# A change to a kernel

A Trainium2 kernel in raw Bass. Each change is traced through the code before it is run; then its result is given, and at the end why.

## The inputs

From the reference program:

~~~python
D_MODEL = 1024
BATCH = 1
SEQ = 512
DEPTH = 1
MEM_LEN = 256
MIX_WIDTH = D_MODEL
HGRN_WIDTH = MIX_WIDTH // 2
MLSTM_WIDTH = MIX_WIDTH - HGRN_WIDTH
HGRN_HEADS = 4
HGRN_HEAD_DIM = HGRN_WIDTH // HGRN_HEADS
MLSTM_HEADS = 4
MLSTM_HEAD_DIM = MLSTM_WIDTH // MLSTM_HEADS
CONV_WIDTH = 5
XATTN_HEADS = 4
XATTN_HEAD_DIM = D_MODEL // XATTN_HEADS
D_FF = 4 * D_MODEL
CHUNK = 64
NORM_EPS = 1e-6
MLSTM_FGATE_BIAS = 3.0
IN_SPLITS = (HGRN_WIDTH, HGRN_WIDTH, HGRN_WIDTH, HGRN_WIDTH, HGRN_WIDTH,
             MLSTM_WIDTH, MLSTM_WIDTH, MLSTM_WIDTH, MLSTM_WIDTH,
             MLSTM_HEADS, MLSTM_HEADS, MLSTM_HEADS, MLSTM_HEADS)
D_IN = 5 * HGRN_WIDTH + 4 * MLSTM_WIDTH + 4 * MLSTM_HEADS
ATT_HEADS = 8
ATT_KV_HEADS = 2
ATT_HEAD_DIM = 64
ATT_GROUP = ATT_HEADS // ATT_KV_HEADS
ATT_Q_DIM = ATT_HEADS * ATT_HEAD_DIM
ATT_KV_DIM = ATT_KV_HEADS * ATT_HEAD_DIM
WINDOW = 128
ATT_BLOCK = 128
ROPE_DIM = ATT_HEAD_DIM // 4
ROPE_THETA = 500000.0
GLA_HEADS = 4
EPS = 1e-6
def setup_inputs(seed=0):
    out = dict(first_inputs(seed))
    for name, value in second_inputs(seed + 1).items():
        if name != "x":
            out[name + "_2"] = value
    return out
def setup_inputs(seed=0):
    import zlib
    import numpy as np
    out = dict(_drawn_inputs(seed))
    spreads = {}
    factors = {'norm_xattn': 7.923,
     'norm_mem': 4.104,
     'mlstm_conv_b': 5.558,
     'attn_sink_2': 57.519,
     'norm_ple_2': 3.007}
    for name, (base, spread) in spreads.items():
        noise = np.random.default_rng([zlib.crc32(name.encode()), seed]).standard_normal(out[name].shape)
        drawn = base * np.exp(spread * noise) if base else spread * noise
        out[name] = __import__('jax').numpy.asarray(drawn.astype(out[name].dtype))
    for name, factor in factors.items():
        out[name] = (out[name] * factor).astype(out[name].dtype)
    return out
~~~

## The kernel

This version passes the check below. Parts that the changes do not touch are left out, as marked.

~~~python
from contextlib import ExitStack
from itertools import chain
import numpy as np
import concourse.bass as bass
from concourse import mybir
ALU = mybir.AluOpType
ACT = mybir.ActivationFunctionType
F32 = mybir.dt.float32
F32R = mybir.dt.float32r
I32 = mybir.dt.int32
AX = mybir.AxisListType
P = 128
S = 512
D = 1024
ST = S // P
KT = D // P
# ... lines 17 to 35 left out
STAGES = [("norm_mix", KT), ("proj_h", 20), ("gz", 1), ("hgrn", HG_OPS, LEFT), ("proj_m", 16, RIGHT),
# ... lines 37 to 41 left out
          ("norm_mix2", KT), ("proj_a", 8), ("z", 1), ("turn_qk", 6, LEFT), ("attn", 8 * 8, LEFT), ("proj_g", 8, RIGHT),
          ("proj_v", 8, RIGHT), ("alpha", 8, LEFT), ("gatt", 8, RIGHT), ("yatt", 8), ("gla", GLA_OPS, LEFT),
          ("proj_r", 8 + 8, RIGHT), ("turn_gla", KT, LEFT),
# ... lines 45 to 47 left out
COLUMNS = ((("norm_mix", "norm_mix", 0, 8), ("norm_xattn", "norm_xattn", 0, 8), ("norm_mem", "norm_mem", 0, 8), ("norm_mlp", "norm_mlp", 0, 8),
            ("norm_mix_2", "norm_mix_2", 0, 8), ("norm_ffn_2", "norm_ffn_2", 0, 8), ("norm_ple_2", "norm_ple_2", 0, 8),
            ("b_qf", "b_in", 0, 12), ("b_mqk", "b_in", 2560, 8), ("conv_w", "mlstm_conv_w", 0, 40), ("conv_b", "mlstm_conv_b", 0, 8)),
           (("mix_g", "hgrn_norm", 0, 4), ("mix_g2", "mlstm_norm", 0, 4), ("gla_g", "gla_norm_2", 0, 8),
            ("bias_f", "gla_gate_bias_fwd_2", 0, 4), ("bias_b", "gla_gate_bias_bwd_2", 0, 4)))
BASE, BANK, USE = {}, [], []
_uses = [0] * 8
for _name, _count, *_where in STAGES:
    BASE[_name] = len(BANK)
    _where = _where[0] if _where else tuple(range(8))
    for _i in range(_count):
        BANK.append(_where[_i % len(_where)])
        USE.append(_uses[BANK[-1]])
        _uses[BANK[-1]] += 1
def program(nc, A, out):
    ctx = ExitStack()
    with ctx:
        build(nc, ctx, A, out)
def build(nc, ctx, A, out):
    def sb(name, shape, dt=F32):
        return ctx.enter_context(nc.sbuf_tensor(name, shape, dt))
    x_keep = nc.dram_tensor("x_keep", (S, D), F32, kind="Internal").ap()
    p_keep = nc.dram_tensor("p_keep", (P, 8 * 512), F32, kind="Internal").ap()
    def sem(name):
        return ctx.enter_context(nc.semaphore(name))
    arena_at = -(-nc.sbuf_base // 32) * 32
    arena = sb("arena", [P, ARENA])
    arena_r = nc.alloc_sbuf_tensor_at("arena_r", [P, ARENA], F32R, offset=arena_at)
    X = sb("X", [P, ST, D])
    shared_at = -(-nc.sbuf_base // 32) * 32
    shared = sb("shared", [P, 4 * PANEL])
# ... lines 79 to 81 left out
    ident = sb("ident", [P, P])
    ones = sb("ones", [P, S])
    chunk_mask = sb("chunk_mask", [P, 4 * CW])
    levels_m = sb("levels_m", [P, 2, len(LEVELS), 64])
    tri = sb("tri", [P, 3, P])
# ... lines 87 to 92 stand in the diff
    class Area:
        def __init__(self, at=0, of=None):
            self.at, self.of = at, arena if of is None else of
        def take(self, *dims):
            n = int(np.prod(dims))
            a = self.of[:, self.at:self.at + n]
            self.at += n
            assert self.at <= ARENA, self.at
            if len(dims) == 1:
                return a
            names = "abcdef"[:len(dims)]
            return a.rearrange(f"p ({' '.join(names)}) -> p {' '.join(names)}", **dict(zip(names, dims)))
    bank_full = [sem(f"bank_full{i}") for i in range(8)]
# ... lines 106 to 112 stand in the diff
            sems[name] = sem(name)
        return sems[name]
# ... lines 115 to 120 left out
    def bank_written(eng, n):
        eng.wait_ge(bank_full[BANK[n]], USE[n] + 1)
    def bank_take(eng, n):
        bank_written(eng, n)
# ... lines 125 to 127 left out
    def bank_done(eng, n):
        eng.wait_ge(bank_free[BANK[n]], USE[n] + 1)
    def release_own(eng, ins, n):
        bank_release(ins, n)
        bank_done(eng, n)
    class Chain:
        def __init__(self, eng, name):
            self.eng, self.sem, self.n = eng, sem(name), 0
        def __call__(self, ins):
            self.n += 1
# ... lines 138 to 152 stand in the diff
    part_used = sem("part_used")
    def add(w, c0, n, base, groups=4, k0=0, kt=KT, closes=True, split=True):
        nonlocal own_signals, split_count
        count = min(4, kt)
        kp = kt // count
        first = len(parts)
        for q in range(count):
            last = closes and q == count - 1
            src = w[0, (k0 + q * kp) * P:(k0 + (q + 1) * kp) * P, c0:c0 + n].rearrange("(k p) n -> p k n", p=P)
# ... lines 162 to 165 left out
            parts.append(dict(src=src, kp=kp, n=n, k0=q * kp, split=split_count if split else 0,
                              bank=base + groups - 1 if last else None, signal=own_signals))
        panels.append(dict(parts=range(first, len(parts)), base=base, groups=groups, closes=closes))
    def stage(name, w, cols, base=None, **kw):
        PB[name] = len(panels)
        for i, c0 in enumerate(cols):
            add(w, c0, 512, (BASE[name] if base is None else base) + 4 * i, **kw)
    W1, W2 = A["w_in"], A["w_in_2"]
    stage("proj_h", W1, range(0, 2560, 512))
    stage("proj_m", W1, range(2560, 4608, 512))
    PB["xk"] = len(panels)
    for i in range(2):
        add(A["w_xkv"], 512 * i, 512, BASE["xk%d" % i])
    PB["xv"] = len(panels)
    for i in range(2):
        add(A["w_xkv"], D + 512 * i, 512, BASE["xv"] + 2 * i, groups=MT_)
    stage("out1", A["w_out"], (0, 512))
    stage("xqkv", A["w_xq"], (0, 512))
    stage("xout", A["w_xo"], (0, 512))
    for half in range(2):
        stage("up%d" % half, A["w_up"], range(2048 * half, 2048 * half + 2048, 512))
        PB["down%d" % half] = len(panels)
        for i in range(2):
            for k in range(2):
                add(A["w_down"], i * 512, 512, BASE["down%d" % half] + 4 * i, k0=(2 * half + k) * KT, closes=k == 1)
    PB["proj_a"] = len(panels)
    add(W2, 0, 512, BASE["proj_a"])
    add(W2, 512, 256, BASE["proj_a"] + 4)
    stage("proj_g", W2, (768, 1280))
    stage("proj_v", W2, (1792, 2304))
    stage("gatt", W2, (3872, 4384))
    PB["yatt"] = len(panels)
    add(A["w_branch_attn_2"], 0, D, BASE["yatt"], groups=8, kt=4)
    stage("proj_r", W2, (4896, 5408, 2816, 3328))
    stage("ygla", A["w_branch_gla_2"], (0, 512))
    PB["out2"] = len(panels)
    add(A["w_out_2"], 0, 512, BASE["out2a"])
    add(A["w_out_2"], 512, 512, BASE["out2b"])
    late = len(parts)
    stage("ple_gate", A["w_ple_gate_2"], (0, 512))
# ... lines 206 to 210 left out
    def part_done(eng, p):
        if parts[p]["bank"] is not None:
            bank_written(eng, parts[p]["bank"])
        else:
            eng.wait_ge(part_used, parts[p]["signal"])
# ... lines 216 to 220 left out
    COL = {}
    for which in range(2):
        at = 0
        for name, _, _, count in COLUMNS[which]:
# ... lines 225 to 227 left out
        which, c = COL[name]
# ... lines 229 to 232 left out
    sink = small[:, 96:104]
    pos_f = small[:, 104:108]
    sm_a, sm_b, sm_c, sm_d = (small[:, 112 + 16 * i:128 + 16 * i] for i in range(4))
    pos_i = small[:, 180:184].bitcast(I32)
    invf = small[:, 184:192]
# ... lines 238 to 259 left out
    WG = Area(vm_at).take(KT, P)
# ... lines 261 to 286 left out
    def first_act(act):
        act.wait_ge(S_("consts"), 1)
        act.activation(small[:, 19:20], eps_, ACT.Sqrt)
        for j in range(ST + 1):
            if j < ST:
                act.wait_ge(S_("x_in%d" % j), 16)
                act.activation(XS[:, j, :], X[:, j, :], ACT.Square, scale=1.0 / 32.0, accum_out=mean8[:, 0, 0, j:j + 1]).then_inc(S_("first_sq"), 1)
# ... lines 294 to 319 left out
    eight = lambda name: range(BASE[name], BASE[name] + 8)
    def fused_act(act, tag, added, gain, dst, base, whole=False):
# ... lines 322 to 330 left out
        for i in range(2):
            act.activation(half(XS, ST - 1, i), half(X, ST - 1, i), ACT.Copy, scale=inv[:, 0, ST - 1:ST]).then_inc(S_("fused_xa"), 1)
# ... lines 333 to 339 left out
    def fused_dve(dve, link, tag, added, gain, dst, base, whole=False):
# ... lines 341 to 366 left out
    def final_mix_act(act, added):
# ... lines 368 to 379 left out
        for i in range(2):
            act.activation(half(XS, ST - 1, i), half(XS, ST - 1, i), ACT.Copy, scale=inv[:, 1, ST - 1:ST]).then_inc(S_("fused_xa"), 1)
        for d in range(KT):
            evac_hi(act, BASE["norm_mix2"] + d, XTS[:, 0, d, :], par("norm_mix_2", d))
    def final_mix_dve(dve, link, added):
        dve.wait_ge(S_("nf_in"), 16)
        for i in range(2):
            for j in range(ST):
# ... lines 388 to 390 left out
                dve.tensor_tensor(half(XS, j, i), half(X, j, i), bc[:, i * 512:(i + 1) * 512], ALU.mult).then_inc(S_("xg"), 1)
# ... lines 392 to 413 left out
    class Hidden:
        def __init__(self, first):
            self.first = first
    def product(pe, w, x, fm, toks=S, cn=512, ready=None):
        for _ in product_steps(pe, w, x, fm, toks, cn, ready):
            pass
    def product_steps(pe, w, x, fm, toks=S, cn=512, ready=None):
        panel = panels[w]
        for p in panel["parts"]:
# ... lines 423 to 436 left out
            for g in range(panel["groups"]):
# ... lines 438 to 440 left out
                for kk in range(part["kp"]):
                    k = part["k0"] + kk
                    for a, b in pairs:
# ... lines 444 to 446 left out
                        else:
                            j, c0 = g % ST, g // ST * 512
# ... lines 449 to 461 left out
    def split_parts_of(pool, link, name, count=None, skip=0, takes_over=False):
        todo = [p for w in range(PB[name], next_stage(name)) for p in panels[w]["parts"] if parts[p]["split"]]
        if takes_over:
            pool.wait_ge(S_("w_split"), parts[todo[skip]]["split"] - 1)
        for p in todo[skip:None if count is None else skip + count]:
            pool.wait_ge(raw_full[p % 4], 16 * (p // 4 + 1))
            s_ = parts[p]["split"]
            if s_ > 2:
                part_done(pool, split_parts[s_ - 3])
            hi, lo = split_slot(p)
            link(pool.tensor_tensor(hi, raw(p), small[:, 18:19].to_broadcast([P, hi.shape[1]]), ALU.add))
            pool.tensor_tensor(lo, raw(p), hi.bitcast(F32), ALU.subtract).then_inc(S_("w_split"), 1)
            split_turn[0] += 1
# ... lines 475 to 500 left out
        for _ in range(count):
            next(steps, None)
    def gates_product(pe, w, bank, n, count):
        pe.wait_ge(S_("gates_split"), count)
# ... lines 505 to 509 left out
    def evac_hi(act, n, dst, gain=1.0, toks=S):
        bank = bank_take(act, n)
        act.activation(dst, bank[:, 0:toks], ACT.Copy, scale=gain).then_inc(S_("x_hi"), 1)
# ... lines 513 to 606 left out
    def hg_act(act):
        hi, done = [2], [0]
        def keys_of(m):
# ... lines 610 to 612 left out
            act.activation(HK, NLK[:, d, :, c * C:(c + 1) * C], ACT.Exp, scale=-1.0).then_inc(S_("h_k"), 1)
# ... lines 614 to 619 left out
        for m in range(2 * ST):
            d, i, c = chunk_of(m)
            cv = hg_view(CH, d, c)
            for l, b in enumerate(LEVELS):
# ... lines 624 to 628 left out
                act.activation(k, k, ACT.Exp, scale=-1.0 if d == 0 else 1.0).then_inc(S_("h_e"), 1)
# ... lines 630 to 781 left out
        for _ in steps:
# ... lines 783 to 832 left out
    def mix_turn(pe, n0, d0, count=4):
# ... lines 834 to 843 left out
    def conv_silu(act, part):
# ... lines 845 to 849 left out
        act.drain().then_inc(S_("conv"), 4)
    def conv_taps(dve, link, part):
# ... lines 852 to 858 left out
        dve.sem_inc(S_("conv_y"), 4)
# ... lines 860 to 865 left out
    def mix_act(act, link, hi):
# ... lines 867 to 870 left out
        act.dma_start(MEMX, A["mem"].rearrange("a (j p) d -> p (a j) d", p=P)).then_inc(S_("mem_in"), 16)
# ... lines 872 to 893 left out
        act.activation(RE[0:64, :], RE[0:64, :], ACT.Exp, scale=-1.0).then_inc(S_("rows"), 1)
# ... lines 895 to 897 left out
        act.drain().then_inc(S_("cols"), 1)
# ... lines 899 to 909 left out
        act.dma_start(X[:, :, :], A["x"].rearrange("a (j p) d -> p (a j) d", p=P)).then_inc(S_("x_again"), 16)
# ... lines 911 to 951 left out
    def mix_dve(dve, link):
# ... lines 953 to 961 left out
        dve.sem_inc(S_("r_a"), 1)
# ... lines 963 to 982 left out
        dve.sem_inc(S_("mt"), 1)
# ... lines 984 to 1007 left out
        for h in range(H):
            if h:
                bank_written(dve, cell_out(h - 1, ST - 1))
            for s in range(ST):
                weigh(h, s)
            for d in range(2):
                dve.sem_inc(bank_free[BANK[spread(h, d)]], 1)
# ... lines 1015 to 1056 left out
    ZW = Area(0).take(KT, P)
    ZWS = Area(KT * P, arena_r).take(2, KT, P)
    ZT = Area(3 * KT * P).take(S)
    UP = Area(3 * KT * P + S).take(S)
# ... lines 1061 to 1073 left out
    SCO = a.take(2, ST, 384)
    PRO = a.take(3, ST, 384)
# ... lines 1076 to 1084 stand in the diff
    cg_at = sco_at + KT * S
    a = Area(cg_at + 2 * H * ST * CW)
    MID, NMID, END = (a.take(2, H, ST) for _ in range(3))
    a = Area(gla_at)
    QE, KE, KF = (a.take(H, C) for _ in range(3))
    QF, AT_, KDT_ = ([a.take(H, C) for _ in range(2)] for _ in range(3))
    GST = a.take(H, 256)
    SQD = [a.take(256) for _ in range(2)] + [levels_m.rearrange("p d l x -> p (d l x)")[:, 256 * i:256 * i + 256] for i in range(2)]
    GR = [bc[:, :].rearrange("p (j x) -> p j x", j=ST), Area(ST * D).take(ST, 512)]
# ... lines 1094 to 1104 left out
    XG = [a.take(KT, P) for _ in range(2)]
    OH = [a.take(ST, 2, CAP) for _ in range(2)]
    AOH = [a.take(2, S) for _ in range(2)]
# ... lines 1108 to 1112 left out
    ring = [a.take(XPANEL) for _ in range(6)]
    ring += [shared[:, i * XPANEL:(i + 1) * XPANEL] for i in (2, 3, 0, 1, 4, 5, 6, 7)]
    assert len(ring) == RING
# ... lines 1116 to 1120 left out
    PS_ = [arena[:, hg_at + 512 * i:hg_at + 512 * i + 512] for i in range(6)] + [bc[:, 512 * i:512 * i + 512] for i in range(2)]
# ... lines 1122 to 1133 left out
    NH = 8
    att_pairs = [(n, kb) for n in range(ST) for kb in (n - 1, n, n + 1) if 0 <= kb < ST]
    att_order = []
    for h in range(NH + 2):
        if h < NH:
            att_order += [("score", h, n) for n in range(ST)]
        if h >= 2:
            att_order += [("turn", h - 2, i) for i in range(3)] + [("out", h - 2, 0)]
    att_bank = {x: BASE["attn"] + i for i, x in enumerate(att_order)}
    rope_steps = 8
    att_steps = [rope_steps + (56 * (k + 1) + 63) // 64 for k in range(len(att_order))]
    def att_evacuate(act, done, k):
        while done[0] < 16 and 16 * (done[0] // 4) + 12 + done[0] % 4 < (att_steps[k - 1] if k else rope_steps):
            i = done[0]
            n = (BASE["proj_g"] if i < 8 else BASE["proj_v"] - 8) + i
            bank = bank_take(act, n)
            if i < 4:
                ins = act.activation(GQ[:, i, :], bank[:, :], ACT.Copy, scale=128 ** -0.5)
# ... lines 1152 to 1188 left out
    def attn_act(act):
        done, place = [0], {x: k for k, x in enumerate(att_order)}
        for h in range(NH + 2):
            if h < NH:
# ... lines 1193 to 1199 left out
                act.activation(att_cell(sm_d, h), att_cell(sm_b, h), ACT.Exp, bias=sink[:, h:h + 1]).then_inc(S_("aexp"), 1)
# ... lines 1201 to 1213 left out
    def attn_dve(dve, link):
        dve.memset(SCO[:, :, 0, 0:P], NEG)
        link(dve.memset(SCO[:, :, ST - 1, 2 * P:3 * P], NEG))
        for h in range(NH + 3):
# ... lines 1218 to 1223 left out
            if h < NH:
# ... lines 1225 to 1234 left out
                dve.tensor_scalar(att_cell(sm_b, h), att_cell(sm_a, h), sink[:, h:h + 1], -1.0, ALU.max, ALU.mult).then_inc(S_("amax"), 1)
# ... lines 1236 to 1304 left out
    def gla_act(act, link):
# ... lines 1306 to 1357 left out
        act.drain().then_inc(S_("gr"), 1)
# ... lines 1359 to 1444 left out
    def expert_load(sp, q):
        e, c, w, i = q % 2, q // 2 % 4, q // 8 % 3, q // 24
        src = A[("w_exp_gate_2", "w_exp_up_2", "w_exp_down_2")[w]][0, 2 * i + e, 2 * c * P:(2 * c + 2) * P, :]
        if q >= RING:
            sp.wait_ge(S_("x_used"), (q - RING) // 2 + 1)
        sp.dma_start(ring[q % RING].rearrange("p (k n) -> p k n", k=2), src.rearrange("(k p) n -> p k n", p=P)).then_inc(panels_full[q // 2 % (RING // 2)], 16)
    def expert_product(pe, name, w, i):
        banks_ = [bank_claim(pe, x_bank[name, i, h]) for h in range(2)]
        for c in range(4):
# ... lines 1454 to 1468 left out
            else:
                ins.then_inc(bank_full[BANK[x_bank[name, i, 1]]], 1)
                pe.drain().then_inc(S_("x_used"), 1)
# ... lines 1472 to 1515 left out
    def expert_act(act, i):
        for h in range(2):
# ... lines 1518 to 1521 left out
            act.sem_inc(bank_free[BANK[n]], 1)
# ... lines 1523 to 1530 left out
    def expert_choice(dve, i):
# ... lines 1532 to 1534 left out
        dve.tensor_tensor(OH[i % 2], iota[:, :].unsqueeze(1).unsqueeze(1).to_broadcast(cells),
                          SLOT[:, :, 2 * i:2 * i + 2].unsqueeze(3).to_broadcast(cells), ALU.is_equal).then_inc(S_("oh"), 1)
        dve.wait_ge(S_("oh"), i + 1)
        dve.tensor_tensor(AOH[i % 2][:, 0].rearrange("p (j e c) -> p j e c", j=ST, e=2), OH[i % 2],
                          AFF[:, :, 2 * i:2 * i + 2].unsqueeze(3).to_broadcast(cells), ALU.mult).then_inc(S_("aoh"), 1)
    def expert_gathered(dve, i):
        if i == PAIRS:
            return
        which, c0 = COL["norm_ffn_2"]
        for half in range(2):
            n = x_bank["x", i, half]
            bank = bank_take(dve, n)
            gain = PT[:, which, c0 + 4 * half:c0 + 4 * half + 4].unsqueeze(2).to_broadcast([P, 4, P])
# ... lines 1548 to 1551 left out
    def expert_dve(dve, i):
# ... lines 1553 to 1555 left out
        for h in range(2):
# ... lines 1557 to 1562 left out
            dve.sem_inc(bank_free[BANK[n]], 1)
# ... lines 1564 to 1569 left out
    def ple_evacuate(act, g):
        bank = bank_take(act, ple[g])
# ... lines 1572 to 1578 stand in the diff
        def rest(name, skip=2):
            split_parts_of(pool, link, name, skip=skip)
        def split_gates(w, parts_):
            shape = list(parts_.shape)[2:]
            w = w.rearrange("p (j r) n -> p j (r n)", j=shape[0])
            link(pool.tensor_tensor(parts_[:, 0], w, small[:, 18:19].unsqueeze(2).to_broadcast([P] + shape), ALU.add))
            pool.tensor_tensor(parts_[:, 1], w, parts_[:, 0].bitcast(F32), ALU.subtract).then_inc(S_("gates_split"), 1)
        pool.memset(small[:, :], 0.0).then_inc(S_("zeroed"), 1)
        link(pool.memset(ident[:, :], 0.0))
# ... lines 1588 to 1604 stand in the diff
        pool.memset(tri[:, :, :], 1.0)
        link(pool.memset(band[:, :, :], 0.0))
        split_lo(pool, link, "proj_h", lo_at, 5)
        for i, (bs, st, cmul) in enumerate(((0, 1, -1), (-1, -1, 1), (0, -1, 1))):
# ... lines 1609 to 1617 left out
        for d in range(2):
            for l, b in enumerate(LEVELS):
# ... lines 1620 to 1622 left out
                link(pool.affine_select(out=m, in_=m, compare_op=ALU.is_ge, fill=0.0, base=-lo,
                                        pattern=[[-2 * b, 64 // b], [0, b]], channel_multiplier=1))
# ... lines 1625 to 1631 stand in the diff
        mix_pool(pool, link)
        rest("out1", 0)
        bank_written(pool, cell_out(H - 1, ST - 1))
# ... lines 1635 to 1673 stand in the diff
        n = BASE["gz"]
        gates_product(pe, WGS, bank_claim(pe, n), n, 1)
# ... lines 1676 to 1712 left out
        fused_pe(pe, "n5", BASE["norm_mix2"])
        turned_mix2 = range(BASE["norm_mix2"], BASE["norm_mix2"] + KT)
        product(pe, PB["proj_a"], XB, fm=False, ready=turned_mix2)
# ... lines 1716 to 1722 stand in the diff
        for i in range(6):
            n = BASE["turn_qk"] + i
            bank = bank_claim(pe, n)
            for j in range(ST):
                src = (AQ[:, j, 2 * i:2 * i + 2, :].rearrange("p h x -> p (h x)") if i < 4
# ... lines 1728 to 1736 stand in the diff
            r = slice(32 * (i // 4), 32 * (i // 4) + 16)
            bank = bank_claim(pe, n)
            bank_ready(pe.matmul(bank[:, :], UP[r, (i % 4) * P:(i % 4 + 1) * P], ZT[r, :], start=True, stop=True), n)
            run_steps(steps, 1)
        for _ in steps:
# ... lines 1742 to 1748 stand in the diff
        gla_turn(pe, 0)
        for _ in steps:
            pass
        gla_turn(pe, 1)
        for i in range(2):
            product(pe, PB["ygla"] + i, [GTS[:, b] for b in range(2)], fm=True, ready=eight("turn_gla"))
        product(pe, PB["out2"], XB, fm=False, ready=eight("ygla"))
# ... lines 1756 to 1799 left out
        fused_pe(pe, "n7", BASE["norm_ple"])
        for i in range(2):
# ... lines 1802 to 1812 stand in the diff
            bank_release(act.activation(QH[:, h, :], bank[:, :], ACT.Silu, bias=par("b_qf", h)), n)
        for d in range(2):
# ... lines 1815 to 1821 left out
            link(act.activation(t, t, ACT.Exp, scale=-1.0))
# ... lines 1823 to 1831 left out
        fused_act(act, "n2", eight("out1"), "norm_xattn", XTS, BASE["norm_x"])
# ... lines 1833 to 1836 left out
        def powers(h):
            for i in range(ST * h, ST * h + ST):
                n = BASE["xscore"] + i
                act.wait_ge(S_("xmax"), i + 1)
                bank_release(act.activation(XPA[:, i // ST, i % ST, :], banks[BANK[n]][:, 0:MEM], ACT.Exp, bias=sm_b[:, i:i + 1], scale=256 ** -0.5,
                                            accum_out=sm_c[:, i:i + 1]), n)
        def turned_powers(h):
            for k in range(MT_):
                n = BASE["xturn"] + 2 * h + k
                bank = bank_take(act, n)
                if h >= 2:
                    bank_written(act, BASE["xpv"] + 2 * (h - 2) + 1)
# ... lines 1849 to 1864 left out
        fused_act(act, "n4", eight("xout"), "norm_mlp", XTS, BASE["norm_mlp"])
        for half_ in range(2):
            for f in range(16):
                n = BASE["up%d" % half_] + f
                bank_done(act, n)
# ... lines 1870 to 1890 stand in the diff
                bank_done(act, BASE["alpha"] + 4 * d + i)
            if d:
                act.wait_ge(S_("gt_used"), 1)
            link(act.activation(GT, CG[:, d].rearrange("p h c x -> p (h c) x")[:, :, 1:CW], ACT.Abs))
            link(act.activation(GT, GT, ACT.Exp, scale=-1.0))
            act.activation(GT, GT, ACT.Ln, bias=1.0).then_inc(S_("ln_g"), 1)
        for i in range(8):
# ... lines 1898 to 1904 stand in the diff
        for i in range(8):
            n = BASE["ygla"] + i
            act.wait_ge(S_("y_sum"), i + 1)
            act.activation(XTS[:, 0, i, :], banks[BANK[n]][:, :], ACT.Copy).then_inc(S_("y_hi"), 1)
        act.dma_start(X[:, :, :], x_keep.rearrange("(j p) d -> p j d", p=P)).then_inc(S_("x_back"), 16)
        act.dma_start(PIN[:, :, :], A["p_2"][0].rearrange("a (j p) d -> p (a j) d", p=P)).then_inc(S_("p_in"), 16)
        act.dma_start(WP[:, :, :], A["w_ple_2"][0].rearrange("(k p) n -> p k n", p=P)).then_inc(S_("wp_in"), 16)
        act.dma_start(WR[:, :, :], A["w_router_2"][0].rearrange("(k p) n -> p k n", p=P)).then_inc(S_("wr_in"), 16)
        act.dma_start(bc[:, D:2 * D], A["norm_final_2"].partition_broadcast(P)).then_inc(S_("gain_in"), 16)
# ... lines 1914 to 1924 left out
        act.drain().then_inc(S_("p_out"), 1)
        act.wait_ge(S_("p_out"), 1)
        act.dma_start(p_keep[:, 0:6 * 512], arena[:, hg_at:hg_at + 6 * 512]).then_inc(S_("p_kept"), 16)
        act.dma_start(p_keep[:, 6 * 512:8 * 512], bc[:, 0:D]).then_inc(S_("p_kept"), 16)
# ... lines 1929 to 1932 left out
        for i in range(2):
# ... lines 1934 to 1939 left out
            for j in range(ST):
                act.wait_ge(S_("x_ple"), i * ST + j + 1)
                last = act.activation(SQF[:, i, j, :], half(X, j, i), ACT.Square, scale=1.0 / 32.0, accum_out=mean8[:, 0, i, j:j + 1])
# ... lines 1943 to 1945 left out
        act.wait_ge(S_("end_r"), 1)
        for j in range(2):
# ... lines 1948 to 1954 stand in the diff
        dve.memset(eps_, EPS).then_inc(S_("consts"), 1)
# ... lines 1956 to 1961 stand in the diff
            bank_release(dve.tensor_scalar(CH[:, d, h, :, 1:CW], bank[:, :].rearrange("p (c x) -> p c x", x=C), par("b_qf", 4 + i), None, ALU.add), n)
        dve.wait_ge(S_("chunk_mask"), 1)
# ... lines 1964 to 1973 left out
        dve.sem_inc(S_("cum_h"), 1)
        dve.wait_ge(S_("bc_in"), 64)
        for j in range(ST):
            n = BASE["proj_h"] + 12 + j
            bank = bank_take(dve, n)
            bank_release(dve.tensor_tensor(VH[:, j, :], bank[:, :], bc[:, 0:512], ALU.add), n)
        for j in range(ST):
            n = BASE["proj_h"] + 16 + j
            bank = bank_take(dve, n)
            bank_release(dve.tensor_tensor(GATE[:, j, 0:512], bank[:, :], bc[:, 512:1024], ALU.add), n)
# ... lines 1984 to 1992 left out
        fused_dve(dve, link, "n2", eight("out1"), "norm_xattn", XTS, BASE["norm_x"])
        def shares(h):
# ... lines 1995 to 1997 left out
            dve.tensor_tensor(XPA[:, h], XPA[:, h], sm_d[:, c].unsqueeze(2).to_broadcast([P, ST, MEM]), ALU.mult).then_inc(S_("xprob"), 1)
# ... lines 1999 to 2009 left out
        fused_dve(dve, link, "n4", eight("xout"), "norm_mlp", XTS, BASE["norm_mlp"])
        for half_ in range(2):
# ... lines 2012 to 2025 left out
            if half_ == 0:
                add_dve(dve, eight("down0"))
        final_mix_dve(dve, link, BASE["down1"])
        for j in range(ST):
            n = BASE["proj_a"] + j
            bank = bank_take(dve, n)
            bank_release(dve.tensor_copy(AQ[:, j].rearrange("p h x -> p (h x)"), bank[:, :]), n)
        for j in range(ST):
# ... lines 2034 to 2059 stand in the diff
            dve.tensor_tensor(r[2], t2, cs, ALU.mult)
            link(dve.tensor_tensor(r[3], t1, sn, ALU.mult))
            dve.tensor_tensor(t1, r[0], r[1], ALU.subtract)
            link(dve.tensor_tensor(t2, r[2], r[3], ALU.add))
        ks = AKV[:, :, 0:128].rearrange("p j (g x) -> p j g x", g=2)
# ... lines 2065 to 2073 stand in the diff
            bank = bank_take(dve, n)
            bank_release(dve.tensor_scalar(CG[:, i // 4, i % 4, :, 1:CW], bank[:, :].rearrange("p (c x) -> p c x", x=C),
                                           par("bias_f" if i < 4 else "bias_b", i % 4), None, ALU.add), n)
        for d in range(2):
# ... lines 2078 to 2080 left out
            dve.sem_inc(S_("gt_used"), 1)
# ... lines 2082 to 2089 left out
        dve.tensor_tensor(OTS[:, 1], OT, OTS[:, 0].bitcast(F32), ALU.subtract).then_inc(S_("ots"), 1)
        for i in range(8):
            n = BASE["yatt"] + i
# ... lines 2093 to 2099 stand in the diff
            if i < 8:
                bank = bank_take(dve, BASE["ygla"] + i)
# ... lines 2102 to 2113 left out
        release_own(dve, dve.tensor_tensor(AFF[:, :, :], logits, sm_a[:, 0:ST].unsqueeze(2).to_broadcast([P, ST, NE]), ALU.subtract), n)
        dve.sem_inc(S_("rmax"), 1)
# ... lines 2116 to 2118 left out
        dve.tensor_tensor(AFF[:, :, :], AFF[:, :, :], sm_c[:, 0:ST].unsqueeze(2).to_broadcast([P, ST, NE]), ALU.mult).then_inc(S_("aff"), 1)
# ... lines 2120 to 2137 left out
        gain = bc[:, D:2 * D]
# ... lines 2139 to 2161 left out
    def _(sp):
        x = A["x"].rearrange("a (j p) d -> p (a j) d", p=P)
        for j in range(ST):
            sp.dma_start(X[:, j, :], x[:, j, :]).then_inc(S_("x_in%d" % j), 16)
        sp.dma_start(PT[:, :, :], A["columns"].rearrange("p (w n) -> p w n", w=2)).then_inc(S_("cols_in"), 16)
        def load(p):
            if p >= 4:
                if parts[p - 4]["split"]:
                    sp.wait_ge(S_("w_split"), parts[p - 4]["split"])
                else:
# ... lines 2172 to 2178 stand in the diff
            if q == 6:
                bank_written(sp, out2[7])
            if q == 8:
                bank_written(sp, BASE["router"])
            expert_load(sp, q)
        sp.wait_ge(S_("x_used"), x_panel(PAIRS - 1, 1, 3, 1) // 2 + 1)
        sp.dma_start(PP[:, :, :, :], p_keep.rearrange("p (i j d) -> p i j d", i=2, j=ST)).then_inc(S_("pp_in"), 16)
        for p in range(late, len(parts)):
            load(p)
        y = out.rearrange("a (j p) d -> p (a j) d", p=P)
        for n, name in ((1, "y_act"), (1, "y_dve"), (2, "y_act"), (2, "y_dve")):
            j = n - 1 if name == "y_act" else n + 1
# ... lines 2191 to 2197 stand in the diff
        'p_2', 'positions_2', 'norm_mix_2', 'w_in_2', 'gla_gate_up_fwd_2', 'gla_gate_bias_fwd_2',
        'gla_gate_up_bwd_2', 'gla_gate_bias_bwd_2', 'attn_sink_2', 'gla_norm_2', 'w_branch_attn_2',
        'w_branch_gla_2', 'w_out_2', 'norm_ffn_2', 'w_router_2', 'w_exp_gate_2', 'w_exp_up_2', 'w_exp_down_2',
        'norm_ple_2', 'w_ple_gate_2', 'w_ple_2', 'norm_final_2']
def kernel(**inputs):
    import numpy as _np
    import concourse.bacc as _bacc
    from concourse import mybir as _mybir
    from concourse.bass_utils import run_bass_kernel_spmd as _run
    nc = _bacc.Bacc("TRN2", target_bir_lowering=False, num_devices=1)
    arrays, args = {}, {}
    for name in _INS:
        a = _np.ascontiguousarray(inputs[name])
        arrays[f"in_{name}"] = a
        args[name] = nc.dram_tensor(f"in_{name}", a.shape, _mybir.dt.from_np(a.dtype), kind="ExternalInput").ap()
    cols = _np.zeros((P, 2, P), _np.float32)
    for which in range(2):
        at = 0
        for _, name, first, count in COLUMNS[which]:
            cols[:, which, at:at + count] = arrays[f"in_{name}"].reshape(-1)[first:first + count * P].reshape(count, P).T
# ... lines 2218 to 2223 stand in the diff
    program(nc, args, out)
    r = _run(nc, [arrays], core_ids=[0])
    return r.results[0]["out_0"]
~~~

## The check

Each version is built for the chip and then run in the instruction-level simulator with its race detector on. The run must end, and the outputs must be finite and agree with the reference within bounds. A version can fail by a data race, a semaphore race, a deadlock, NaN or inf, wrong values, a read of memory that it has not written, or a refusal by the build. The simulator fills memory that was never written with NaN and refuses most reads of bytes that still belong to an earlier tile.

## Change 1, to the kernel above

~~~diff
--- before.py
+++ after.py
@@ -87,6 +87,8 @@
     band = sb("band", [P, 3, P])
     iota = sb("iota", [P, CAP])
     PT = sb("PT", [P, 2, P])
+    rope = sb("rope", [P, 6, ST, 8])
+    CS_, SN_, ANG = rope[:, 0], rope[:, 1], rope[:, 2:6]
     bc = sb("bc", [P, 2048])
     small = sb("small", [P, 256])
     banks = [ctx.enter_context(nc.psum_tensor(f"bank{i}", [P, S], F32)) for i in range(8)]
@@ -106,7 +108,6 @@
     bank_free = [sem(f"bank_free{i}") for i in range(8)]
     panels_full = [sem(f"panels_full{i}") for i in range(RING // 2)]
     raw_full = [sem(f"raw_full{i}") for i in range(4)]
-    stage_end = sem("stage_end")
     sems = {}
     def S_(name):
         if name not in sems:
@@ -138,15 +139,6 @@
             ins.then_inc(self.sem, 1)
             self.eng.wait_ge(self.sem, self.n)
             return ins
-    met = []
-    class Stages:
-        def __init__(self, eng):
-            self.eng, self.n = eng, 0
-            met.append(self)
-        def __call__(self):
-            self.n += 1
-            self.eng.drain().then_inc(stage_end, 1)
-            self.eng.wait_ge(stage_end, 4 * self.n)
     panels, parts = [], []
     PB = {}
     own_signals = split_count = 0
@@ -1076,9 +1068,7 @@
     a = Area(sco_at)
     AQ = a.take(ST, 8, 64)
     KDUP = a.take(ST, 2, 2, 64)
-    CS_, SN_ = a.take(ST, 8), a.take(ST, 8)
     RT = a.take(4, ST, 8, 8)
-    ANG = a.take(4, ST, 8)
     OTS = Area(gla_at + 4 * S, arena_r).take(2, 4, S)
     MERGED = Area(sco_at).take(KT, S)
     CG = Area(sco_at + KT * S).take(2, H, ST, CW)
@@ -1572,7 +1562,6 @@
         bank_release(act.activation(PS_[g], bank[:, :], ACT.Copy), ple[g])
     @block.gpsimd
     def _(pool):
-        meet = Stages(pool)
         link = Chain(pool, "pool_own")
         def early(name):
             split_parts_of(pool, link, name, count=2)
@@ -1588,17 +1577,10 @@
         pool.affine_select(out=ident[:, :], in_=ident[:, :], compare_op=ALU.not_equal, fill=1.0, base=0,
                            pattern=[[-1, P]], channel_multiplier=1).then_inc(S_("ident"), 1)
         early("proj_h")
-        for i, c0 in enumerate((1536, 2048, 3584, 4096)):
-            pool.dma_start(bc[:, i * 512:(i + 1) * 512], A["b_in"][0, c0:c0 + 512].partition_broadcast(P)).then_inc(S_("bc_in"), 16)
-        pool.dma_start(sink, A["attn_sink_2"][0].partition_broadcast(P)).then_inc(S_("sink_in"), 16)
-        pool.dma_start(pos_i, A["positions_2"].rearrange("a (j p) -> p (a j)", p=P), allow_slow_non_contiguous=True).then_inc(S_("sink_in"), 16)
         link(pool.memset(chunk_mask[:, :], 1.0))
         for d in range(2):
             pool.memset(CH[:, d, :, :, 0:1], 0.0)
         pool.memset(chunk_mask[:, :].rearrange("p (c x) -> p c x", c=4)[:, :, 0:1], 0.0).then_inc(S_("chunk_mask"), 1)
-        link(pool.memset(WG[:, :, :], 0.0))
-        for q in range(4):
-            pool.dma_start(WG[:, :, 32 * q:32 * q + 4], W1[0, :, 4608 + 4 * q:4612 + 4 * q].rearrange("(k p) n -> p k n", p=P)).then_inc(S_("wg_in"), 16)
         lo_at = [2]
         split_lo(pool, link, "proj_h", lo_at, 4)
         pool.memset(ones[:, :], 1.0)
@@ -1625,7 +1607,7 @@
                 pool.affine_select(out=m, in_=m, compare_op=ALU.is_ge, fill=0.0, base=hi,
                                    pattern=[[2 * b, 64 // b], [0, b]], channel_multiplier=-1)
         assert lo_at[0] == 20
-        pool.wait_ge(S_("wg_in"), 64)
+        pool.wait_ge(S_("wg_in"), 16)
         split_gates(WG, WGS)
         early("proj_m")
         hg_pool(pool, link)
@@ -1635,39 +1617,22 @@
         pool.dma_start(bc[:, 0:D], A["norm_final"].partition_broadcast(P)).then_inc(S_("nf_in"), 16)
         for name in ("xqkv", "xout", "up0", "down0", "up1", "down1"):
             rest(name, 0)
-        bank_written(pool, BASE["norm_mix2"] + KT - 1)
-        link(pool.memset(ZW[:, :, :], 0.0))
-        zc = W2[0, :, 3840:3872].rearrange("(k p) n -> p k n", p=P)
-        for i in range(2):
-            pool.dma_start(ZW[:, :, 32 * i:32 * i + 16], zc[:, :, 16 * i:16 * i + 16]).then_inc(S_("zw_in"), 16)
-        for i, nm in enumerate(("gla_gate_up_fwd_2", "gla_gate_up_bwd_2")):
-            pool.dma_start(UP[32 * i:32 * i + 16, :], A[nm][0]).then_inc(S_("up_in"), 16)
         rest("proj_a", 0)
-        pool.wait_ge(S_("zw_in"), 32)
+        pool.wait_ge(S_("zw_in"), 16)
         split_gates(ZW, ZWS)
-        early("proj_g")
-        meet()
-        split_parts_of(pool, link, "proj_g", skip=2, count=2)
-        pool.wait_ge(S_("up_in"), 32)
-        meet()
-        rest("proj_g", 4)
+        rest("proj_g", 0)
         rest("proj_v", 0)
-        early("gatt")
-        meet()
+        bank_written(pool, att_bank["turn", NH - 1, 2])
         for d in range(2):
             pool.memset(CG[:, d, :, :, 0:1], 0.0)
         pool.drain().then_inc(S_("cg_zero"), 1)
-        rest("gatt")
-        rest("yatt", 0)
-        early("proj_r")
-        meet()
-        rest("proj_r")
+        for name in ("gatt", "yatt", "proj_r"):
+            rest(name, 0)
         rest("ygla", 0)
         rest("out2", 0)
         rest("ple_gate", 0)
     @block.tensor
     def _(pe):
-        meet = Stages(pe)
         first_pe(pe)
         for i in range(5):
             product(pe, PB["proj_h"] + i, XB, fm=i < 3, ready=eight("norm_mix") if i == 0 else None)
@@ -1716,7 +1681,6 @@
         product(pe, PB["proj_a"] + 1, XB, fm=False, cn=256, ready=turned_mix2)
         n = BASE["z"]
         gates_product(pe, ZWS, bank_claim(pe, n), n, 2)
-        meet()
         steps = chain(*(product_steps(pe, PB["proj_g"] + i, XB, fm=i < 2) for i in range(4)))
         run_steps(steps, rope_steps)
         pe.wait_ge(S_("roped"), 1)
@@ -1728,9 +1692,10 @@
                        else KDUP[:, j, i - 4].rearrange("p u x -> p (u x)"))
                 ins = pe.transpose(bank[:, j * P:(j + 1) * P], src, ident[:, :])
             bank_ready(ins, n)
-        meet()
+        for i in range(6):
+            bank_done(pe, BASE["turn_qk"] + i)
         attn_pe(pe, steps)
-        meet()
+        pe.wait_ge(S_("up_in"), 32)
         steps = chain(*(product_steps(pe, PB["gatt"] + i, XB, fm=True) for i in range(2)))
         for i in range(8):
             n = BASE["alpha"] + i
@@ -1742,7 +1707,6 @@
             pass
         pe.wait_ge(S_("ots"), 1)
         product(pe, PB["yatt"], [OTS[:, b] for b in range(2)], fm=True)
-        meet()
         steps = chain(*(product_steps(pe, PB["proj_r"] + i, XB, fm=i < 2) for i in range(4)))
         gla_pe(pe, steps)
         run_steps(steps, 8)
@@ -1802,11 +1766,13 @@
             product(pe, PB["ple_gate"] + i, XB, fm=False, ready=eight("norm_ple"))
     @block.scalar
     def _(act):
-        meet = Stages(act)
         link = Chain(act, "act_own")
         first_act(act)
         hi = [2]
         split_hi(act, "proj_h", hi, 6)
+        act.wait_ge(S_("ang"), 1)
+        act.activation(SN_, ANG[:, 0], ACT.Sin)
+        act.activation(CS_, ANG[:, 0], ACT.Sin, scale=0.5).then_inc(S_("sin"), 1)
         for h in range(H):
             n = BASE["proj_h"] + h
             bank = bank_take(act, n)
@@ -1870,21 +1836,18 @@
                 link(act.activation(HR[:, f % 4, :], HR[:, f % 4, :], ACT.Square))
                 act.activation(HTS[:, 0, f, :], HR[:, f % 4, :], ACT.Copy).then_inc(S_("ht_hi"), 1)
         final_mix_act(act, BASE["down1"])
+        act.dma_start(ZW[:, :, :], A["z_weights"].rearrange("p (k n) -> p k n", k=KT)).then_inc(S_("zw_in"), 16)
+        for i, nm in enumerate(("gla_gate_up_fwd_2", "gla_gate_up_bwd_2")):
+            act.dma_start(UP[32 * i:32 * i + 16, :], A[nm][0]).then_inc(S_("up_in"), 16)
         act.wait_ge(S_("x_final"), 1)
         act.dma_start(x_keep.rearrange("(j p) d -> p j d", p=P), X[:, :, :]).then_inc(S_("x_kept"), 16)
         bank = bank_take(act, BASE["z"])
         bank_release(act.activation(ZT[0:48, :], bank[0:48, :], ACT.Copy), BASE["z"])
-        meet()
-        act.wait_ge(S_("ang"), 1)
-        act.activation(SN_[:, :, :], ANG[:, 0], ACT.Sin)
-        act.activation(CS_[:, :, :], ANG[:, 0], ACT.Sin, scale=0.5).then_inc(S_("sin"), 1)
         for i in range(6):
             n = BASE["turn_qk"] + i
             bank = bank_take(act, n)
             bank_release(act.activation(QT[:, i, :] if i < 4 else KTT[:, i - 4, :], bank[:, :], ACT.Copy), n)
-        meet()
         attn_act(act)
-        meet()
         act.activation(OTS[:, 0], OT, ACT.Copy).then_inc(S_("ot_hi"), 1)
         for d in range(2):
             for i in range(4):
@@ -1898,7 +1861,6 @@
             n = BASE["gatt"] + i
             bank = bank_take(act, n)
             bank_release(act.activation(MERGED[:, i, :], bank[:, :], ACT.Sigmoid), n)
-        meet()
         act.wait_ge(S_("x_kept"), 16)
         gla_act(act, link)
         act.activation(SGG, SGG, ACT.Sigmoid).then_inc(S_("sgg"), 1)
@@ -1948,7 +1910,6 @@
             act.activation(X[:, j, :], XS[:, j, :], ACT.Copy, scale=inv[:, 0, j:j + 1]).then_inc(S_("y_act"), 1)
     @block.vector
     def _(dve):
-        meet = Stages(dve)
         link = Chain(dve, "dve_own")
         freq = (500000.0 ** (-np.arange(0, 16, 2, dtype=np.float32) / np.float32(16))).astype(np.float32)
         dve.wait_ge(S_("zeroed"), 1)
@@ -1956,6 +1917,22 @@
         for i in range(8):
             dve.memset(invf[:, i:i + 1], float(freq[i]))
         first_dve(dve, link)
+        dve.wait_ge(S_("sink_in"), 32)
+        link(dve.tensor_copy(pos_f, pos_i))
+        link(dve.tensor_tensor(ANG[:, 0], pos_f.unsqueeze(2).to_broadcast([P, ST, 8]), invf.unsqueeze(1).to_broadcast([P, ST, 8]), ALU.mult))
+        link(dve.tensor_scalar(ANG[:, 1], ANG[:, 0], float(1 / (2 * np.pi)), None, ALU.mult))
+        link(dve.tensor_copy(ANG[:, 2].bitcast(I32), ANG[:, 1]))
+        link(dve.tensor_copy(ANG[:, 1], ANG[:, 2].bitcast(I32)))
+        c1 = 6.28125
+        c2 = float(np.float32(np.round((2 * np.pi - c1) * 2 ** 21) / 2 ** 21))
+        c3 = float(2 * np.pi - c1 - c2)
+        for c in (c1, c2, c3):
+            link(dve.scalar_tensor_tensor(ANG[:, 0], ANG[:, 1], -c, ANG[:, 0], ALU.mult, ALU.add))
+        link(dve.tensor_scalar(ANG[:, 0], ANG[:, 0], 3.1415925, -3.1415925, ALU.min, ALU.max))
+        dve.sem_inc(S_("ang"), 1)
+        dve.wait_ge(S_("sin"), 1)
+        link(dve.tensor_tensor(CS_, CS_, CS_, ALU.mult))
+        link(dve.tensor_scalar(CS_, CS_, -2.0, 1.0, ALU.mult, ALU.add))
         for i in range(8):
             d, h, n = i // 4, i % 4, BASE["proj_h"] + 4 + i
             bank = bank_take(dve, n)
@@ -2034,26 +2011,10 @@
             n = BASE["proj_a"] + 4 + j
             bank = bank_take(dve, n)
             bank_release(dve.tensor_copy(AKV[:, j, :], bank[:, 0:256]), n)
-        meet()
-        link(dve.tensor_copy(pos_f, pos_i))
-        link(dve.tensor_tensor(ANG[:, 0], pos_f.unsqueeze(2).to_broadcast([P, ST, 8]), invf.unsqueeze(1).to_broadcast([P, ST, 8]), ALU.mult))
-        link(dve.tensor_scalar(ANG[:, 1], ANG[:, 0], float(1 / (2 * np.pi)), None, ALU.mult))
-        link(dve.tensor_copy(ANG[:, 2].bitcast(I32), ANG[:, 1]))
-        link(dve.tensor_copy(ANG[:, 1], ANG[:, 2].bitcast(I32)))
-        c1 = 6.28125
-        c2 = float(np.float32(np.round((2 * np.pi - c1) * 2 ** 21) / 2 ** 21))
-        c3 = float(2 * np.pi - c1 - c2)
-        for c in (c1, c2, c3):
-            link(dve.scalar_tensor_tensor(ANG[:, 0], ANG[:, 1], -c, ANG[:, 0], ALU.mult, ALU.add))
-        link(dve.tensor_scalar(ANG[:, 0], ANG[:, 0], 3.1415925, -3.1415925, ALU.min, ALU.max))
-        dve.sem_inc(S_("ang"), 1)
-        dve.wait_ge(S_("sin"), 1)
-        link(dve.tensor_tensor(CS_[:, :, :], CS_[:, :, :], CS_[:, :, :], ALU.mult))
-        link(dve.tensor_scalar(CS_[:, :, :], CS_[:, :, :], -2.0, 1.0, ALU.mult, ALU.add))
         for x, nh in ((AQ, 8), (AKV[:, :, 0:128].rearrange("p j (h x) -> p j h x", h=2), 2)):
             t1, t2 = x[:, :, :, 0:8], x[:, :, :, 8:16]
-            cs = CS_[:, :, :].unsqueeze(2).to_broadcast([P, ST, nh, 8])
-            sn = SN_[:, :, :].unsqueeze(2).to_broadcast([P, ST, nh, 8])
+            cs = CS_.unsqueeze(2).to_broadcast([P, ST, nh, 8])
+            sn = SN_.unsqueeze(2).to_broadcast([P, ST, nh, 8])
             r = [RT[:, i, :, 0:nh, :] for i in range(4)]
             dve.tensor_tensor(r[0], t1, cs, ALU.mult)
             dve.tensor_tensor(r[1], t2, sn, ALU.mult)
@@ -2065,9 +2026,8 @@
         for u in range(2):
             last = dve.tensor_copy(KDUP[:, :, :, u, :], ks)
         last.then_inc(S_("roped"), 1)
-        meet()
+        bank_written(dve, BASE["turn_qk"] + 5)
         attn_dve(dve, link)
-        meet()
         dve.wait_ge(S_("cg_zero"), 1)
         for i in range(8):
             n = BASE["alpha"] + i
@@ -2093,7 +2053,6 @@
             bank = bank_take(dve, n)
             bank_done(dve, BASE["gatt"] + i)
             bank_release(dve.tensor_tensor(MERGED[:, i, :], bank[:, :], MERGED[:, i, :], ALU.mult), n)
-        meet()
         gla_dve(dve, link)
         dve.wait_ge(S_("sgg"), 1)
         for i in range(9):
@@ -2172,7 +2131,15 @@
                     part_done(sp, p - 4)
             part = parts[p]
             sp.dma_start(raw(p).rearrange("p (k n) -> p k n", k=part["kp"]), part["src"]).then_inc(raw_full[p % 4], 16)
-        for p in range(late):
+        for p in range(4):
+            load(p)
+        for i, c0 in enumerate((1536, 2048, 3584, 4096)):
+            sp.dma_start(bc[:, i * 512:(i + 1) * 512], A["b_in"][0, c0:c0 + 512].partition_broadcast(P)).then_inc(S_("bc_in"), 16)
+        sp.wait_ge(S_("zeroed"), 1)
+        sp.dma_start(sink, A["attn_sink_2"][0].partition_broadcast(P)).then_inc(S_("sink_in"), 16)
+        sp.dma_start(pos_i, A["positions_2"].rearrange("a (j p) -> p (a j)", p=P), allow_slow_non_contiguous=True).then_inc(S_("sink_in"), 16)
+        sp.dma_start(WG[:, :, :], A["g_weights"].rearrange("p (k n) -> p k n", k=KT)).then_inc(S_("wg_in"), 16)
+        for p in range(4, late):
             load(p)
         bank_done(sp, BASE["ygla"] + 7)
         for q in range(2 * 4 * 3 * PAIRS):
@@ -2191,7 +2158,6 @@
             sp.wait_ge(S_(name), n)
             sp.dma_start(y[:, j, :], X[:, j, :]).then_inc(S_("stored"), 16)
         sp.wait_ge(S_("stored"), 16 * ST)
-    assert len({m.n for m in met}) == 1, [m.n for m in met]
     assert split_turn[0] == split_count
 _INS = ['x', 'mem', 'norm_mix', 'norm_xattn', 'norm_mem', 'norm_mlp', 'norm_final', 'w_in', 'b_in', 'hgrn_lb_logits',
         'hgrn_norm', 'mlstm_conv_w', 'mlstm_conv_b', 'mlstm_norm', 'w_out', 'w_xq', 'w_xkv', 'w_xo', 'w_up', 'w_down',
@@ -2218,6 +2184,14 @@
             at += count
     for q in range(4):
         cols[32 * q:32 * q + 4, 1, P - 1] = arrays["in_b_in"][0, 4608 + 4 * q:4612 + 4 * q]
+    gw, zw = (_np.zeros((P, KT, P), _np.float32) for _ in range(2))
+    for q in range(4):
+        gw[:, :, 32 * q:32 * q + 4] = arrays["in_w_in"][0, :, 4608 + 4 * q:4612 + 4 * q].reshape(KT, P, 4).transpose(1, 0, 2)
+    for i in range(2):
+        zw[:, :, 32 * i:32 * i + 16] = arrays["in_w_in_2"][0, :, 3840 + 16 * i:3856 + 16 * i].reshape(KT, P, 16).transpose(1, 0, 2)
+    for name, a in (("g_weights", gw), ("z_weights", zw)):
+        arrays[f"in_{name}"] = a.reshape(P, KT * P)
+        args[name] = nc.dram_tensor(f"in_{name}", (P, KT * P), _mybir.dt.float32, kind="ExternalInput").ap()
     arrays["in_columns"] = cols.reshape(P, 2 * P)
     args["columns"] = nc.dram_tensor("in_columns", (P, 2 * P), _mybir.dt.float32, kind="ExternalInput").ap()
     out = nc.dram_tensor("out_0", (1, S, D), _mybir.dt.float32, kind="ExternalOutput").ap()
~~~

### Trace

1. Hunks in order.
 - `rope` [P,6,ST,8] F32 is added; `CS_`, `SN_`, `ANG` move there out of the arena.
 - `stage_end` and class `Stages` go, with `meet()` on Pool, PE, Act and DVE.
 - Pool loses the bc, sink, pos_i, WG, ZW and UP DMAs; the `wg_in` target becomes 16 and `zw_in` 16; CG zeroing now waits on `att_bank["turn", NH - 1, 2]`.
 - PE gains six `bank_done` calls on turn_qk and an `up_in` wait of 32.
 - Act gains the early Sin pair and the ZW and UP DMAs.
 - DVE gets the angle arithmetic early and `bank_written(dve, BASE["turn_qk"] + 5)` before `attn_dve`.
 - SP gains the bc, sink, pos_i and WG DMAs.
 - The host builds `g_weights` and `z_weights`.

2. Space and shapes. `rope` is 6*4*8*4 = 768 bytes per partition, a small growth; the total cannot be formed because `ARENA` is left out. `rope[:, 2:6]` is [P,4,4,8], so `ANG[:, 0..3]` exist, and `CS_` is [P,4,8], as the rotation wants. In the arena `ANG` was the last take before fixed `Area(...)` addresses, and `RT` still has room at its new place. Nothing fails here.

3. Host arrays. `gw[:, :, 32q:32q+4]` takes 1024x4 reshaped to (8,128,4) and transposed to (128,8,4): element [p,k,n] is row k*128+p, as `"(k p) n -> p k n"` gave. `zw` does the same with 16 columns at 0 and 32. Other columns are zero, so both memsets are replaced by data. Each is one DMA of +16, matching the waits of 16.

4. Does SP's sink or pos_i DMA collide with Pool's memset of `small`? `sp.wait_ge(S_("zeroed"), 1)` precedes both. DVE waits `sink_in` at 32, the full sum of two 16s, before `pos_f`. The `invf` memsets are earlier on DVE, and the linked `pos_f` copy completes after them in the strict FIFO. Closed.

5. Can the early Sin exchange deadlock? Act reaches `wait_ge(S_("ang"), 1)` after `first_act` and `split_hi(..., 6)`, starting at part 2 and so reaching part 5. By the slot rule printed for Pool, split number 6 needs `split_parts[3]`, a part of proj_h panel 0. That panel uses banks 0 to 3 of the second use, which need only the norm_mix releases, made before DVE goes on to the angles. PE does not need the later `proj_h+0` evacuations for it. SP loads parts 0 to 3 before its `zeroed` wait, and Pool raises `zeroed` early. DVE raises `ang`, Act raises `sin` on the second Sin, whose completion covers the first. No cycle is visible.

6. ZW and UP. Previously Pool waited for the last norm_mix2 bank. Now Act issues after `final_mix_act`, which ends with `evac_hi` on all eight norm_mix2 banks, each through `bank_take`. That is the same ordering point. Pool waits `zw_in` 16 before `split_gates`; PE waits `up_in` 32 before alpha. ZT is written by Act before its turn_qk evacuations, and PE's `bank_done` on those six covers it.

7. First removed meeting, before the rotation. DVE rotates AQ and AKV, which it wrote itself; the tables came much earlier on DVE with `link`, and SN_ through `sin`. PE waits `roped` before transposing. This closes without the barrier.

8. Second removed meeting, before attention. SCO starts at sco_at, the same address as AQ. DVE's memset of SCO could overwrite AQ while PE transposes, but `bank_written(dve, BASE["turn_qk"] + 5)` waits for the last transpose, and TensorE completes in program order. Act's QT and KTT copies are covered for PE by `bank_done` on 0 to 5. Act itself took all six banks, so it is past `roped`. Closed.

9. CG zeroing. SCO is 3072 words and PRO 4608, so PRO runs to sco_at+7680; CG starts at sco_at+4096 and overlaps it. PRO must be finished by then: head 7's third turn (i = 2) written means PE has read the last PRO. DVE waits `cg_zero` before alpha writes. On the printed lines this closes.

10. Third removed meeting, after attention, on Act. The printed sequence is now `attn_act(act)` followed directly by `act.activation(OTS[:, 0], OT, ACT.Copy)`. Who writes OT, and what orders it? Act's loop is `range(NH + 2)`, ending at h = 9, the trip on which PE's order issues turn 7 and out 7. DVE's loop is `range(NH + 3)`, ending at h = 10, where h - 3 = 7. The extra trip fits DVE evacuating head h - 3's "out" bank into OT one trip later. The evacuating lines (1218 to 1223) are left out, so this is an inference.

11. Trip by trip under that reading. At h = 3 DVE would take out 0, at h = 6 out 3, at h = 10 out 7. Act's last trip handles head 7's turned probabilities; out 7 cannot be computed until those are evacuated. So Act leaves `attn_act` before out 7 exists in PSUM, and DVE's write of OT comes later still. The next Act instruction reads all of OT. The old `meet()` drained DVE and made Act wait for 4 arrivals; no printed wait replaces it. `ot_hi` runs the other way, Act to DVE.

12. If Act itself wrote OT, is the read safe? `attn_act(act)` takes no `link`, whereas another read-after-write chain on Act, the GT chain, uses `link`. The Trainium skill's Vector engine page states that a same-engine read-after-write without a semaphore can read stale data, with a ScalarE accumulator among its cases. The old barrier's `drain` and wait served here too. Only an unseen wait or explicit drain at the tail of `attn_act` could close it.

13. Remaining meetings, briefly. Before gla, DVE has taken all yatt banks, so PE has finished reading OTS when DVE proceeds. Act's first gla writes are left out and cannot be settled. PE's yatt still waits `ots`, which follows `ot_hi`.

14. Weighing: the early tables, DMAs and first two barriers are replaced by waits that hold. The unclosed place is Act's read of OT after `attn_act`, whose only printed ordering was the removed barrier. The forecast is an unordered access on OT, reported as a data race, ahead of any wrong value it would cause; a wait in the omitted tail of `attn_act` is what would let it pass.

Verdict before the run: it fails with a data race (chance of passing: 36 in 100).

### Result

The version failed with a data race.

~~~text
RaceCondition: Single-core race (core 0)
READ(arena) without proper synchronization with prior op WRITE(arena) which is DVE instruction #683, but this READ is only synchronized with DVE instructions through #678.
Prior Instruction I-13646 : DVE TensorCopy wait:S[bank_full0]>=52 out=[dt.float32@arena_set+18432:[[26960, 128], [1, 512]]] in=[dt.float32@bank0_set:[[512, 128], [1, 512]]]  update:S[bank_free0]++1
Current Instruction I-13661 : DVE TensorTensor out=[dt.float32@arena_set+21504:[[26960, 128], [1, 256]]] in=[dt.float32@arena_set+18432:[[26960, 128], [64, 32], [1, 8]], dt.float32@rope_set:[[192, 128], [8, 4], [0, 8], [1, 8]]] op=AluOpType.mult 
~~~

## Trying a fix

The message names a DVE TensorCopy, #683, that writes 512 words at arena 18432, and the DVE TensorTensor that reads there, ordered only through #678. The write is `AQ[:, 0]` evacuated from proj_a; the read is `t1` in `r[0]`, whose output at 21504 is `RT`. The evacuations raise only `bank_free`, and DVE does not wait on that. The removed `meet()` and the linked angle chain behind it used to separate them; step 7 took DVE's own writes as ordered. A repair needs a completion wait or an explicit drain between the `AQ` copies and the rotation; `bank_done` on proj_a+7, after the last `AKV` copy, covers all eight copies. Two other removed meetings lack a printed wait on Act: before it reads `OT` (likely DVE's write from the last `out` bank), and before `gla_act`, whose scratch likely overlaps `OTS`. Bank waits serve both.

~~~diff
--- before.py
+++ after.py
@@ -1849,4 +1849,5 @@
             bank_release(act.activation(QT[:, i, :] if i < 4 else KTT[:, i - 4, :], bank[:, :], ACT.Copy), n)
         attn_act(act)
+        bank_done(act, att_bank["out", NH - 1, 0])
         act.activation(OTS[:, 0], OT, ACT.Copy).then_inc(S_("ot_hi"), 1)
         for d in range(2):
@@ -1863,4 +1864,5 @@
             bank_release(act.activation(MERGED[:, i, :], bank[:, :], ACT.Sigmoid), n)
         act.wait_ge(S_("x_kept"), 16)
+        bank_done(act, BASE["yatt"] + 7)
         gla_act(act, link)
         act.activation(SGG, SGG, ACT.Sigmoid).then_inc(S_("sgg"), 1)
@@ -2012,4 +2014,5 @@
             bank = bank_take(dve, n)
             bank_release(dve.tensor_copy(AKV[:, j, :], bank[:, 0:256]), n)
+        bank_done(dve, BASE["proj_a"] + 7)
         for x, nh in ((AQ, 8), (AKV[:, :, 0:128].rearrange("p j (h x) -> p j h x", h=2), 2)):
             t1, t2 = x[:, :, :, 0:8], x[:, :, :, 8:16]
~~~

The proj_a+7 release is the last of the eight DVE copies, so the rotation starts after all of them. The Act waits name banks that DVE frees without needing any later Act instruction, so no cycle is visible, and later increments on those banks follow the counted ones through PE's claims. The remaining risk is an overlap in left-out attention or gla lines that only the removed meetings ordered. Chance of passing: 74 in 100.

The patched version passed the check.

The run confirms that the patched version passes, in the simulator and not on a chip, and the proj_a+7 wait cures the fault. Both Act waits rest on left-out lines, and no run tested either alone, so neither is proven to be needed. The yatt+7 wait, needed or not, also holds `gla_act` for DVE's last yatt release. No further place to mend shows in the printed lines.

## Why change 1 failed

The check asks for a wait on a completion, or an explicit drain, between a DVE write and a DVE read of the same bytes. The Trainium skill's Vector engine page says that the engine's own pipeline flush does not make such a read safe, and that a semaphore does. Before the change, the meeting's drain and wait supplied it.

On a chip (not run) this pair probably does no harm: the page measures stale reads between consecutive ops and says one intervening DVE op removes them, and here the other copies intervene. The measured cases are not this one.

The trace in hindsight. It reached the outcome by a wrong cause. Steps 10 to 12 and 14 decided it, on OT after `attn_act`; the message names AQ.

Step 7 is false: "This closes without the barrier." DVE having written AQ itself is the hazard; no wait follows the copies. Step 14 repeats it: "first two barriers are replaced by waits that hold"; the first had no replacement for AQ.

Steps 10 to 12 rest on left-out evacuation lines, and step 8's SCO address on an unprinted base. The OT doubt stays open: the failing run stopped earlier, and the patched version waits for the last "out" bank before Act reads OT, so neither run settles it.

To carry over. When a barrier containing a drain is removed from a raw kernel, check same-engine pairs as well as cross-engine ones: each read by the Vector or Scalar engine of data that the same engine wrote before the barrier needs an explicit drain of that engine in between, or a wait on an increment made at the completion of that write, of a later compute instruction of that engine, or of a drain on it, or on an increment that another engine makes after such a wait.
